# A change to a kernel

A Trainium2 kernel in raw Bass. Each change is traced through the code before it is run; then its result is given, and at the end why.

## The inputs

From the reference program:

~~~python
D_MODEL = 1024
BATCH = 1
SEQ = 512
DEPTH = 2
N_A = (DEPTH + 1) // 2
N_B = DEPTH - N_A
GLA_HEADS = 4
QK_DIM = D_MODEL // 2
V_DIM = D_MODEL
DK = QK_DIM // GLA_HEADS
DV = V_DIM // GLA_HEADS
GATE_RANK = 16
GATE_NORMALIZER = 16.0
CHUNK = 64
A_IN_DIM = 2 * QK_DIM + V_DIM + GATE_RANK + V_DIM
SB_HEADS = 16
SB_HEAD_DIM = D_MODEL // SB_HEADS
SB_DIM = SB_HEADS * SB_HEAD_DIM
Q_BLOCK = 128
N_GROUPS = 4
EXPERTS_PER_GROUP = 4
N_EXPERTS = N_GROUPS * EXPERTS_PER_GROUP
TOP_K = 2
D_EXPERT = D_MODEL // 2
RMS_EPS = 1e-6
kernel_name = "yoco_gla_stickbreaking_hmoe"
_drawn_inputs = setup_inputs
def setup_inputs(seed: int = 0) -> dict:
    key = jax.random.key(seed)
    ks = iter(jax.random.split(key, 32))
    f32 = jnp.float32
    def nrm(shape, scale):
        return jax.random.normal(next(ks), shape, f32) * scale
    def gain(shape):
        return 1.0 + 0.01 * jax.random.normal(next(ks), shape, f32)
    D = D_MODEL
    return {
        "x": jax.random.normal(next(ks), (BATCH, SEQ, D), f32),
        "a_norm": gain((N_A, D)),
        "a_w_in": nrm((N_A, D, A_IN_DIM), D ** -0.5),
        "a_w_gk2": nrm((N_A, GATE_RANK, QK_DIM), GATE_RANK ** -0.5),
        "a_b_gk2": nrm((N_A, QK_DIM), 0.01),
        "a_o_norm": gain((N_A, DV)),
        "a_w_out": nrm((N_A, V_DIM, D), V_DIM ** -0.5),
        "kv_norm": gain((D,)),
        "w_kv": nrm((D, 2 * SB_DIM), D ** -0.5),
        "b_norm": gain((N_B, D)),
        "b_w_q": nrm((N_B, D, SB_DIM), D ** -0.5),
        "b_w_out": nrm((N_B, SB_DIM, D), SB_DIM ** -0.5),
        "m_norm": gain((DEPTH, D)),
        "m_w_group": nrm((DEPTH, D, N_GROUPS), D ** -0.5),
        "m_b_group": nrm((DEPTH, N_GROUPS), 0.01),
        "m_w_expert": nrm((DEPTH, D, N_EXPERTS), D ** -0.5),
        "m_b_expert": nrm((DEPTH, N_EXPERTS), 0.01),
        "m_w_gate": nrm((DEPTH, N_EXPERTS, D, D_EXPERT), D ** -0.5),
        "m_w_up": nrm((DEPTH, N_EXPERTS, D, D_EXPERT), D ** -0.5),
        "m_w_down": nrm((DEPTH, N_EXPERTS, D_EXPERT, D), D_EXPERT ** -0.5),
        "final_norm": gain((D,)),
    }
def setup_inputs(seed=0):
    import zlib
    import numpy as np
    out = dict(_drawn_inputs(seed))
    spreads = {}
    factors = {'a_b_gk2': 3.748,
     'kv_norm': 4.57,
     'b_norm': 7.94,
     'm_b_group': 2.79,
     'm_b_expert': 3.998,
     'final_norm': 5.898}
    for name, (base, spread) in spreads.items():
        noise = np.random.default_rng([zlib.crc32(name.encode()), seed]).standard_normal(out[name].shape)
        drawn = base * np.exp(spread * noise) if base else spread * noise
        out[name] = __import__('jax').numpy.asarray(drawn.astype(out[name].dtype))
    for name, factor in factors.items():
        out[name] = (out[name] * factor).astype(out[name].dtype)
    return out
~~~

## The kernel

This version passes the check below. Parts that the changes do not touch are left out, as marked.

~~~python
from contextlib import ExitStack
import concourse.bass as bass
import numpy as np
from concourse import mybir
F32 = mybir.dt.float32
F32R = mybir.dt.float32r
BF16 = mybir.dt.bfloat16
I32 = mybir.dt.int32
U32 = mybir.dt.uint32
ALU = mybir.AluOpType
ACT = mybir.ActivationFunctionType
AX = mybir.AxisListType
P = 128
D = 1024
T = 512
NT = T // P
KT = D // P
EPS = 1e-6
LAYERS = 2
GH, DK, DV, RANK, CHUNK = 4, 128, 256, 16, 64
GATE_NORM = 16.0
QK = GH * DK
GK0 = 2 * QK + D
G0 = GK0 + RANK
NCH = T // CHUNK
# ... lines 26 to 41 left out
BN = 512
BW = BK * BN
RAW, RAW_E = 4, 6
SPLIT, SPLIT_E = 2, 4
A_BLOCKS = 16
E_BLOCKS = 6
L_BLOCKS = A_BLOCKS + NE * E_BLOCKS
# ... lines 49 to 53 left out
        for ins in instructions:
# ... lines 55 to 57 left out
def trunk(nc, x, a_norm, a_w_in, a_w_gk2, a_b_gk2, a_o_norm, a_w_out, kv_norm, w_kv, b_norm, b_w_q,
          b_w_out, m_norm, m_w_group, m_b_group, m_w_expert, m_b_expert, m_w_gate, m_w_up, m_w_down,
          final_norm, out):
    with ExitStack() as ctx:
# ... lines 62 to 68 left out
        xn = sb("xn", [P, NT, D])
        xT_hi = sb("xT_hi", [P, KT, T], F32R)
        xT_lo = sb("xT_lo", [P, KT, T], F32R)
        raw = sb("raw", [P, RAW, BW])
# ... lines 73 to 79 left out
        pad = sb("pad", [P, 14336 + DV])
# ... lines 81 to 84 left out
        before = sb("before", [P, P], BF16)
# ... lines 86 to 89 left out
        bgk = sb("bgk", [P, GH])
        r_raw = sb("r_raw", [P, LAYERS, KT, NR])
        r_bias = sb("r_bias", [P, LAYERS, NR])
        ss = sb("ss", [P, 16])
        ms = sb("ms", [P, 16])
        y0 = sb("y0", [P, 16])
        y1 = sb("y1", [P, 16])
        rstd = sb("rstd", [P, 16])
        decay = sb("decay", [P, GH, NCH])
# ... lines 99 to 104 left out
        def region(start, width):
            return pad[:, start:start + width]
        raw_slots = [raw[:, s, :] for s in range(RAW)] + [
            xn[:, 2 * s:2 * s + 2, :].rearrange("p i n -> p (i n)") for s in range(RAW_E - RAW)]
# ... lines 109 to 111 left out
        qT = region(0, 2048).rearrange("p (h t) -> p h t", h=GH)
        kT = region(2048, 2048).rearrange("p (h t) -> p h t", h=GH)
        kinv = region(4096, 2048).rearrange("p (h t) -> p h t", h=GH)
        gate = region(6144, 2048).rearrange("p (h t) -> p h t", h=GH)
        lrT = pad[0:RANK, 4096:4096 + T]
        wgk2 = pad[0:RANK, 4096 + T:4096 + 2 * T]
        v = region(8192, 4096).rearrange("p (i n) -> p i n", i=NT)
# ... lines 119 to 125 stand in the diff
        kst = region(12288, 2 * T).rearrange("p (b t) -> p b t", b=2)
        qst = [region(12288 + 2 * T, 2 * T).rearrange("p (b t) -> p b t", b=2),
               gain[:, :].rearrange("p (b t) -> p b t", b=2)]
        xnf = xn[:, :, :].rearrange("p i n -> p (i n)")
        vst = xnf[:, 2 * ZC:2 * ZC + 2 * T].rearrange("p (b i e) -> p b i e", b=2, i=NT)
        zt = [xnf[:, 0:ZC], xnf[:, ZC:2 * ZC]]
        wt = [raw[:, 0, 0:ZC], raw[:, 1, 0:ZC]]
# ... lines 133 to 136 left out
        over_raw = region(4096, BW)
        y_rows = [xn[:, i, :] for i in range(NT)] + [
# ... lines 139 to 143 left out
        diag = region(13312 + P, NT * P).rearrange("p (i t) -> p i t", i=NT)
        gain_rows = pad[0:5 * KT, 13312:13312 + P]
        free = [6144]
        def scratch(*shape):
            n = int(np.prod(shape))
            free[0] += n
            t = region(free[0] - n, n)
# ... lines 151 to 174 left out
        one16 = sb("one16", [P, NE])
        sel_b = sb("sel_b", [P, NT, NE], BF16)
        ps = ctx.enter_context(nc.psum_tensor("ps", [P, 8, 512], F32))
        psf = ps[:, :, :].rearrange("p b n -> p (b n)")
        def sems(names):
            return {n: sem(n) for n in names.split()}
        x_loaded = [sem(f"x_loaded{i}") for i in range(NT)]
# ... lines 182 to 188 stand in the diff
                 "group_diff second_diff sel_ready places_ready tokens_ready pos_ready combined z_abs L_done L_lo_done oT_lo_done")
        M = sems("gains_tr blk_used xT_tr lr_done gates_done ktok_tr att_done upd_done inter_done logits_done logits_tr "
                 "ranks_done lists_done z_done sums_done av_done")
        G = sems("consts pool_chain masked sg_ready staged gain_loaded zeroed over_ended")
        gathered = [sem(f"gathered{i}") for i in range(2 * NT)]
        def expert_sems(tag):
            names = "x_loaded0 x_loaded1 x_tr x_hi x_lo silu mul h_tr h_hi h_lo y_out y_stored turn out_seen column column_seen"
            return {n: sem(f"{tag}_{n}") for n in names.split()}
        E = expert_sems("first")
# ... lines 198 to 201 left out
        ve, se, te, ge = nc.vector, nc.scalar, nc.tensor, nc.gpsimd
        def number(c, g=0):
            return 12 * g + c
        def expert_part(c):
            return c % L_BLOCKS - A_BLOCKS, c // L_BLOCKS
        def raw_slot(c):
            e = expert_part(c)[0]
            return e % RAW_E if e >= 0 else (e + A_BLOCKS) % RAW
        def raw_loads(c, g=0):
            e, layer = expert_part(c)
            both = (NE * E_BLOCKS // RAW_E, A_BLOCKS // RAW if raw_slot(c) < RAW else 0)
            n = sum(both) * layer + (e // RAW_E + both[1] if e >= 0 else (e + A_BLOCKS) // RAW)
            return 16 * (12 // RAW_E * g + (n + 1))
        def raw_before(c):
            e = expert_part(c)[0]
            return c - (RAW_E if e >= RAW or e < RAW - A_BLOCKS else RAW)
        def split_slot(c):
            e = expert_part(c)[0]
            return e % SPLIT_E if e >= 0 else (e + A_BLOCKS) % SPLIT
        def split_before(c):
            e = expert_part(c)[0]
            return c - (SPLIT_E if e >= SPLIT or e < SPLIT - A_BLOCKS else SPLIT)
        def panel(w, col, k0):
            return w[k0 * P:(k0 + BK) * P, col:col + BN].rearrange("(k p) n -> p k n", p=P)
        a_cols = [0, QK, 2 * QK, 2 * QK + BN, G0, G0 + BN]
        halves = (0, BK)
        streams = [[panel(a_w_in[0], c, k0) for c in a_cols for k0 in halves]
                   + [panel(a_w_out[0], c, k0) for c in (0, BN) for k0 in halves],
                   [panel(w_kv, c, k0) for c in range(0, 2 * D, BN) for k0 in halves]
                   + [panel(b_w_q[0], c, k0) for c in (0, BN) for k0 in halves]
                   + [panel(b_w_out[0], c, k0) for c in (0, BN) for k0 in halves]]
        def expert_block(layer, kind, e, half):
            w = {"g": m_w_gate, "u": m_w_up, "d": m_w_down}[kind][layer]
            w = w[bass.ds(e, 1), :, :].rearrange("o k n -> (o k) n")
            if kind == "d":
                return w[:, half * BN:(half + 1) * BN].rearrange("(k p) n -> p k n", p=P)
            return w[half * BK * P:(half + 1) * BK * P, :].rearrange("(k p) n -> p k n", p=P)
        def blocks_of(layer):
            return layer * L_BLOCKS + A_BLOCKS
        PAIRS = (NE - 2) // 2
        LAST = 4 + E_BLOCKS * (NE - 2)
        def panel_banks(p):
# ... lines 244 to 249 stand in the diff
            elif event % 2:
                eng.wait_ge(V["h_added"], NT * (event // 2) + i + 1)
            else:
                eng.wait_ge(V["combined"], 2 * NT * (event // 2 - 1) + 2 * (i + 1))
        pool_engine = nc.gpsimd
        def over_loop(eng, layer, tile):
            eng.wait_ge(V["pos_ready"], layer + 1)
# ... lines 257 to 262 left out
            if eng.engine != pool_engine.engine:
                eng.wait_ge(G["over_ended"], layer + 1)
        @block.sync
        def _(sp):
            def load(src, c, g=0):
                if raw_before(c) >= 0:
                    sp.wait_ge(V["lo_done"], number(raw_before(c) + 1, g))
                sp.dma_start(raw_slots[raw_slot(c)].rearrange("p (k n) -> p k n", k=BK),
                             src).then_inc(raw_loaded[raw_slot(c)], 16)
            for i in range(NT):
                sp.dma_start(h[:, i, :], x[0, i * P:(i + 1) * P, :]).then_inc(x_loaded[i], 16)
# ... lines 274 to 279 stand in the diff
                    if layer and n == 0:
                        sp.wait_ge(M["av_done"], SH)
                    load(expert_block(layer, kind, 0, half), B + n)
                sp.wait_ge(A["rows_stored"], 16 * NT * (layer + 1))
                for half in (0, 1):
                    load(expert_block(layer, "g", 1, half), B + 4 + half)
                sp.wait_ge(E["x_loaded0"], 16 * (8 * layer + 1))
                def step(e, c, g=0, last=False):
                    for n, (kind, d) in enumerate((("u", 0), ("d", -1), ("d", 0) if last else ("g", 1))):
                        for half in (0, 1):
                            load(expert_block(layer, kind, e + d, half), c + 2 * n + half, g)
                with sp.Fori(0, PAIRS) as g:
                    for k in range(2):
                        step(2 * g + (k + 1), B + 6 + E_BLOCKS * k, g)
                step(NE - 1, B + LAST + 2, last=True)
            for i in range(NT):
                sp.wait_ge(V["xn_ready"], NT * 2 + i + 1)
                sp.dma_start(out[0, i * P:(i + 1) * P, :], xn[:, i, :]).then_inc(out_stored, 16)
            sp.wait_ge(out_stored, 16 * NT)
        @block.scalar
        def _(act):
            def split(c, g=0):
                act.wait_ge(raw_loaded[raw_slot(c)], raw_loads(c, g))
                if split_before(c) >= 0:
                    act.wait_ge(M["blk_used"], number(split_before(c) + 1, g))
                se.copy(hi_slots[split_slot(c)], raw_slots[raw_slot(c)]).then_inc(A["hi_done"], 1)
# ... lines 306 to 313 left out
                router_loads += [(r_raw[:, l, :, 0:NG], m_w_group[l].rearrange("(k p) n -> p k n", p=P)),
                                 (r_raw[:, l, :, NG:NR], m_w_expert[l].rearrange("(k p) n -> p k n", p=P)),
                                 (r_bias[:, l, 0:NG], m_b_group[l].partition_broadcast(P)),
                                 (r_bias[:, l, NG:NR], m_b_expert[l].partition_broadcast(P))]
            def load_small(pairs, done):
                with nc.allow_non_contiguous_dma(reason="512 gate biases and 20 router columns a row"):
                    for dst, src in pairs:
# ... lines 321 to 332 stand in the diff
                    if event == 0 and i == NT - 1:
# ... lines 334 to 340 stand in the diff
                    if gain_no is None:
                        se.copy(xT_hi[:, k, :], ps[:, k % 4, :]).then_inc(A["xT_hi_done"], 1)
                    else:
                        n = KT * gain_no + k
                        se.activation(xT_hi[:, k, :], ps[:, k % 4, :], ACT.Copy,
                                      scale=gainT[:, n:n + 1]).then_inc(A["xT_hi_done"], 1)
            def panel_out(p, last_block, dst, func=ACT.Copy, scale=1.0):
                act.wait_ge(M["blk_used"], last_block + 1)
                se.activation(dst, ps[:, panel_banks(p), :], func, scale=scale).then_inc(A["panel_out"], 1)
            LN_EXP = "natural_log_exp_and_others"
            se.preload_act_table_set(LN_EXP)
            norm_squares(0)
            act.wait_ge(A["small_loaded"], 16 * SMALL)
            se.copy(lr_hi, lr_raw[:, :, :]).then_inc(A["lr_hi_done"], 1)
# ... lines 355 to 359 left out
            se.activation(cum, cum, ACT.Exp, scale=-1.0).then_inc(A["gate_ln"], 1)
            act.wait_ge(A["gate_ln"], 1)
            se.activation(cum, cum, ACT.Ln, bias=1.0).then_inc(A["gate_ln"], 1)
            split(2)
            act.wait_ge(V["gate_cum"], GH)
            se.activation(gate, cum, ACT.Exp, scale=1.0 / GATE_NORM).then_inc(A["gate_exp"], 1)
            se.activation(kinv, cum, ACT.Exp, scale=-1.0 / GATE_NORM).then_inc(A["gate_exp"], 1)
            panel_out(0, 1, qT, scale=DK ** -0.5)
            split(3)
            split(4)
            panel_out(1, 3, kT)
            split(5)
            act.wait_ge(V["gate_toend"], 1)
            se.activation(gate, gate, ACT.Exp, scale=1.0 / GATE_NORM).then_inc(A["gate_exp"], 1)
            split(6)
            panel_out(2, 5, v[:, :, 0:BN])
            split(7)
# ... lines 377 to 392 stand in the diff
            def x_hi(S, i):
                for f in (0, 1):
                    act.wait_ge(S["x_tr"], 2 * i + (f + 1))
                    se.copy(xg_hi[:, 4 * f:4 * f + 4, :],
                            ps[:, 4 + f, 0:4 * CAP].rearrange("p (k c) -> p k c", k=4)).then_inc(S["x_hi"], 1)
            def silu(S, i, reuse=True):
                if reuse:
                    act.wait_ge(S["mul"], i)
                se.activation(sil, ps[0:CAP, 0, :], ACT.Silu).then_inc(S["silu"], 1)
            def h_hi(S, i):
                act.wait_ge(S["h_tr"], i + 1)
                se.copy(ht_hi, ps[:, 6, 0:BK * CAP].rearrange("p (k c) -> p k c", k=BK)).then_inc(S["h_hi"], 1)
            def y_out(S, i, reuse=True):
                if reuse:
                    act.wait_ge(S["y_stored"], 16 * i)
                se.copy(y_sb, psf[0:CAP, 1024:2048]).then_inc(S["y_out"], 1)
            def experts(layer):
# ... lines 410 to 443 left out
                def tile(j):
# ... lines 445 to 447 left out
                    for b, (kind, half) in enumerate((k, f) for k in "gud" for f in (0, 1)):
# ... lines 449 to 455 left out
                        se.copy(w_hi[:, b % SPLIT, :], over_raw).then_inc(W["hi"], 1)
# ... lines 457 to 462 left out
            def router_weights(layer):
                act.wait_ge(A["router_loaded"], 16 * len(router_loads))
                se.copy(r_hi[:, :, :], r_raw[:, layer, :, :]).then_inc(A["r_hi_done"], 1)
            def router(layer):
                act.wait_ge(M["logits_done"], layer + 1)
                se.copy(logitsT, ps[0:NR, 7, :]).then_inc(A["logits_out"], 1)
                for i in range(NT):
                    act.wait_ge(V["xn_ready"], NT * layer + i + 1)
                    act.dma_start(rows[i * P:(i + 1) * P, :], xn[:, i, :]).then_inc(A["rows_stored"], 16)
                act.wait_ge(V["group_diff"], layer + 1)
                se.activation(gd, gd, ACT.Exp).then_inc(A["group_exp"], 1)
                act.wait_ge(V["second_diff"], layer + 1)
                se.activation(ex, dd, ACT.Exp).then_inc(A["second_exp"], 1)
            se.preload_act_table_set(LN_EXP)
            router_weights(0)
            norm_squares(1)
            split(A_BLOCKS + 1)
# ... lines 480 to 484 left out
            se.preload_act_table_set(LN_EXP)
# ... lines 486 to 488 left out
            for q, dst in enumerate((kT1[:, 0:4, :], kT1[:, 4:8, :], v[:, :, 0:BN], v[:, :, BN:2 * BN])):
                split(B + 2 * q + 2)
                panel_out(8 + q, B + 2 * q + 1, dst)
                split(B + 2 * q + 3)
            transposed_hi(4, 3)
            for q in (4, 5):
                split(B + 2 * q + 2)
                panel_out(8 + q, B + 2 * q + 1, qT1[:, 4 * (q - 4):4 * (q - 3), :], scale=SD ** -0.5)
                split(B + 2 * q + 3)
            def softplus(hd, r):
                for p, cols in enumerate(ZPARTS):
                    act.wait_ge(V["z_abs"], 2 * hd + (p + 1))
                    se.activation(zt[r][:, cols], zt[r][:, cols], ACT.Exp, scale=-1.0).then_inc(A["z_exp"], 1)
                    act.wait_ge(A["z_exp"], 2 * hd + (p + 1))
                    se.activation(zt[r][:, cols], zt[r][:, cols], ACT.Ln, bias=1.0).then_inc(A["z_ln"], 1)
            def L_hi(hd, r):
                for p, cols in enumerate(ZPARTS):
                    act.wait_ge(V["L_done"], 2 * hd + (p + 1))
                    se.copy(s_hi[:, cols], zt[r][:, cols]).then_inc(A["L_hi_done"], 1)
            def weights(hd, r, reuse=True):
                if reuse:
                    act.wait_ge(M["av_done"], hd - 1)
                for p, cols in enumerate(ZPARTS):
                    act.wait_ge(M["sums_done"], 2 * hd + (p + 1))
                    se.activation(wt[r][:, cols], z_of(r)[:, cols], ACT.Exp).then_inc(A["weights_done"], 1)
            def oT_hi(q, b):
                act.wait_ge(M["av_done"], 2 * q + 2)
                se.copy(xT_hi[:, bass.ds(q, 1), :].rearrange("p o t -> p (o t)"), ps[:, 6 + b, :]).then_inc(A["oT_hi_done"], 1)
# ... lines 517 to 534 left out
            for n in range(A_BLOCKS - 2, A_BLOCKS + 1):
# ... lines 536 to 538 left out
            split(B + A_BLOCKS + 1)
# ... lines 540 to 542 left out
            se.preload_act_table_set(LN_EXP)
            norm_squares(4)
        @block.vector
        def _(dve):
            link = Chain(dve, V["dve_chain"])
            def split(c, g=0):
                dve.wait_ge(A["hi_done"], number(c + 1, g))
# ... lines 550 to 559 stand in the diff
                link(ve.tensor_tensor(o, a, b, ALU.mult))
# ... lines 561 to 567 stand in the diff
            def normed(use, tiles=range(NT)):
                dve.wait_ge(G["gain_loaded"], 16 * (use + 1))
                for i in tiles:
                    ve.scalar_tensor_tensor(xn[:, i, :], h[:, i, :], rstd[:, i:i + 1], gain[:, :],
                                            ALU.mult, ALU.mult).then_inc(V["xn_ready"], 1)
            def transposed_lo(turn, gain_no=None):
                for k in range(KT):
# ... lines 575 to 578 left out
                    else:
                        n = KT * gain_no + k
                        ve.scalar_tensor_tensor(xT_lo[:, k, :], ps[:, k % 4, :], gainT[:, n:n + 1], xT_hi[:, k, :],
                                                ALU.mult, ALU.subtract).then_inc(V["xT_lo_done"], 1)
            def add_panel(p, last_block, half):
                dve.wait_ge(M["blk_used"], last_block + 1)
                for i in range(NT):
                    d = h[:, i, half * BN:(half + 1) * BN]
                    ins = ve.tensor_tensor(d, d, ps[:, 4 * (p % 2) + i, :], ALU.add)
# ... lines 588 to 601 left out
            for i in range(GH):
                ve.tensor_scalar(gate[:, i, :], ps[:, 4 + i, :], bgk[:, i:i + 1], None, ALU.add).then_inc(V["gates_in"], 1)
            dve.wait_ge(V["gates_in"], GH)
            ve.scalar_tensor_tensor(cum, gate, -1.0, gate, ALU.mult, ALU.max).then_inc(V["gate_abs"], 1)
            dve.wait_ge(A["gate_ln"], 2)
            link(ve.scalar_tensor_tensor(gate, gate, 0.0, cum, ALU.min, ALU.subtract))
            for i in range(GH):
                ve.tensor_tensor_scan(cum[:, i, :], reset, gate[:, i, :], 0.0, ALU.mult, ALU.add).then_inc(V["gate_cum"], 1)
            split(2)
            dve.wait_ge(A["gate_exp"], 1)
            dve.wait_ge(A["panel_out"], 1)
            ve.tensor_tensor(qT, qT, gate, ALU.mult).then_inc(V["q_dec"], 1)
            by_chunk = "p h (c t) -> p (h c) t"
            gate_c, cum_c = gate.rearrange(by_chunk, t=CHUNK), cum.rearrange(by_chunk, t=CHUNK)
            link(ve.tensor_copy(decay[:, :, :].rearrange("p h c -> p (h c)").unsqueeze(2), gate_c[:, :, CHUNK - 1:CHUNK]))
            ve.tensor_tensor(gate_c, cum_c[:, :, CHUNK - 1:CHUNK].broadcast_to([P, GH * NCH, CHUNK]), cum_c,
                             ALU.subtract).then_inc(V["gate_toend"], 1)
            split(3)
            split(4)
            dve.wait_ge(A["gate_exp"], 2)
            dve.wait_ge(A["panel_out"], 2)
            ve.tensor_tensor(kinv, kT, kinv, ALU.mult).then_inc(V["k_inv"], 1)
# ... lines 624 to 633 stand in the diff
                    dve.wait_ge(M["inter_done"], c - 1)
                u = psf[:, 1024 * (c % 2):1024 * (c % 2) + 1024].rearrange("p (h e) -> p h e", h=GH)
                s0, s1 = state[:, c % 2], state[:, (c + 1) % 2]
                if c == 0:
                    ve.tensor_copy(s1, u).then_inc(V["state_done"], GH)
                else:
                    dve.wait_ge(V["state_done"], GH * c)
# ... lines 641 to 662 stand in the diff
            split(15)
            split(16)
            add_panel(7, 15, 1)
            def x_lo(S, i):
                for f in (0, 1):
                    dve.wait_ge(S["x_hi"], 2 * i + (f + 1))
                    ve.tensor_tensor(xg_lo[:, 4 * f:4 * f + 4, :],
                                     ps[:, 4 + f, 0:4 * CAP].rearrange("p (k c) -> p k c", k=4),
                                     xg_hi[:, 4 * f:4 * f + 4, :], ALU.subtract).then_inc(S["x_lo"], 1)
            def mul(S, i, reuse=True):
# ... lines 673 to 675 left out
                ve.tensor_tensor(hid, sil, ps[0:CAP, 1, :], ALU.mult).then_inc(S["mul"], 1)
# ... lines 677 to 721 left out
            def router_weights(layer):
                dve.wait_ge(A["r_hi_done"], layer + 1)
                ve.tensor_tensor(r_lo[:, :, :], r_raw[:, layer, :, :], r_hi[:, :, :], ALU.subtract).then_inc(V["r_lo_done"], 1)
            def router(layer):
# ... lines 726 to 728 left out
                link(tt(lg, ps[:, 6, 0:NT * NR].rearrange("p (i e) -> p i e", i=NT),
                        r_bias[:, layer, :].unsqueeze(1).broadcast_to([P, NT, NR]), ALU.add))
                lgg = lg[:, :, 0:NG]
                link(red(gm, lgg, AX.X, ALU.max))
                tt(gd, lgg, over4(gm, NG), ALU.subtract).then_inc(V["group_diff"], 1)
                link(tt(geq, lgg, over4(gm, NG), ALU.is_equal))
                link(tt(gv, geq, desc4[:, :].unsqueeze(1).broadcast_to([P, NT, NG]), ALU.mult))
                link(red(gvm, gv, AX.X, ALU.max))
# ... lines 737 to 741 left out
                link(ts(gneg, goh, 1e30, -1e30, ALU.mult, ALU.add),
                     *[tt(by_group(em, i), lg[:, i, NG:NR].rearrange("p (g e) -> p g e", g=NG), each_expert(goh, i), ALU.mult)
                       for i in range(NT)])
                link(*[tt(by_group(em, i), by_group(em, i), each_expert(gneg, i), ALU.add) for i in range(NT)])
                def first_max(src, k):
                    one_hot = oh[:, k, :].rearrange("p (i e) -> p i e", i=NT)
                    link(red(m12[:, k, :], src, AX.X, ALU.max))
                    link(tt(eq, src, over4(m12[:, k, :], NE), ALU.is_equal))
                    link(tt(ev, eq, per_expert(desc16[:, :]), ALU.mult))
                    link(red(evm[:, k, :], ev, AX.X, ALU.max))
# ... lines 752 to 754 left out
                link(stt(em2, oh1, -2e30, em, ALU.mult, ALU.add))
                oh2 = first_max(em2, 1)
                tt(sel_b[:, :, :], oh1, oh2, ALU.add).then_inc(V["sel_ready"], 1)
# ... lines 758 to 762 left out
                link(ve.tensor_copy(cnt, ps[:, 5, NT * NE:(NT + 1) * NE]),
                     tt(tmp_rank.rearrange(by_choice, k=2), oh, rank_e.unsqueeze(1).broadcast_to([P, 2, NT * NE]), ALU.mult))
                link(red(rank_k, tmp_rank, AX.X, ALU.add),
                     tt(cnt_over, cnt.unsqueeze(2).broadcast_to([P, NE, STEPS_OVER]),
                        caps[:, :].unsqueeze(1).broadcast_to([P, NE, STEPS_OVER]), ALU.is_gt))
                link(red(ovn, cnt_over, AX.X, ALU.add),
                     tt(rank_over, rank_k.unsqueeze(2).broadcast_to([P, 2 * NT, STEPS_OVER]),
                        caps[:, :].unsqueeze(1).broadcast_to([P, 2 * NT, STEPS_OVER]), ALU.is_ge))
                link(ve.tensor_tensor_scan(ovend, one16[:, :], ovn, 0.0, ALU.mult, ALU.add),
                     red(o_k, rank_over, AX.X, ALU.add),
                     ts(e_k, evm.rearrange("p k i -> p (k i)"), -1.0, float(NE), ALU.mult, ALU.add))
                link(tt(ovbase, ovend, ovn, ALU.subtract),
                     stt(row_k, o_k, -float(CAP), rank_k, ALU.mult, ALU.add),
                     ts(step_k, o_k, 0.0, None, ALU.is_gt))
                link(tt(tmp_base, oh_k, ovbase.unsqueeze(1).broadcast_to([P, 2 * NT, NE]), ALU.mult),
                     tt(at_row, index[:, :].unsqueeze(1).broadcast_to([P, 2 * NT, CAP]),
                        row_k.unsqueeze(2).broadcast_to([P, 2 * NT, CAP]), ALU.is_equal))
                link(red(base_k, tmp_base, AX.X, ALU.add))
                link(tt(base_k, base_k, o_k, ALU.add))
                link(stt(base_k, base_k, float(NE - 1), e_k, ALU.add, ALU.subtract))
                link(tt(base_k, base_k, step_k, ALU.mult))
                link(tt(tile_k, base_k, e_k, ALU.add))
                link(tt(at_tile, index[:, 0:TILES].unsqueeze(1).broadcast_to([P, 2 * NT, TILES]),
                        tile_k.unsqueeze(2).broadcast_to([P, 2 * NT, TILES]), ALU.is_equal))
                for k in range(2):
                    half = slice(NT * k, NT * (k + 1))
                    tt(at_tile_t[:, half, :], at_tile[:, half, :],
                       token_id[:, :].unsqueeze(2).broadcast_to([P, NT, TILES]), ALU.mult).then_inc(V["places_ready"], 1)
                link(stt(p_k, tile_k, float(CAP), row_k, ALU.mult, ALU.add),
# ... lines 792 to 795 left out
                link(red(over_f[:, 0:MAX_OVER], over_cmp, AX.X, ALU.add),
# ... lines 797 to 800 left out
                dve.wait_ge(A["group_exp"], layer + 1)
                dve.wait_ge(A["second_exp"], layer + 1)
                link(red(gs, gd, AX.X, ALU.add),
                     ts(denom, ex, 1.0, None, ALU.add))
                link(ve.reciprocal(gw, gs),
                     ve.reciprocal(rs, denom))
                link(tt(w12[:, 0, :], rs, gw, ALU.mult))
                link(tt(w12[:, 1, :], w12[:, 0, :], ex, ALU.mult))
            def combine(layer):
                for i in range(NT):
                    for k in range(2):
# ... lines 812 to 815 left out
                        ve.scalar_tensor_tensor(h[:, i, :], y_rows[n], w12[:, k, i:i + 1], h[:, i, :],
                                                ALU.mult, ALU.add).then_inc(V["combined"], 1)
# ... lines 818 to 836 left out
            def log_om(hd, r):
# ... lines 838 to 841 left out
                for p, cols in enumerate(ZPARTS):
                    dve.wait_ge(A["z_ln"], 2 * hd + (p + 1))
                    ve.scalar_tensor_tensor(zt[r][:, cols], z_of(r)[:, cols], 0.0, zt[r][:, cols], ALU.max,
                                            ALU.add).then_inc(V["L_done"], 1)
            def L_lo(hd, r):
                for p, cols in enumerate(ZPARTS):
                    dve.wait_ge(A["L_hi_done"], 2 * hd + (p + 1))
# ... lines 849 to 886 left out
        def _(pe):
# ... lines 888 to 891 left out
            def transposed(turn, event=None, use=lambda k: None):
                if event is not None:
                    pe.wait_ge(V["diag_ready"], NT * (event + 1))
                for k in range(KT):
                    if k >= 4:
                        pe.wait_ge(V["xT_lo_done"], KT * turn + k - 3)
                    for i in range(NT):
                        o, cols = ps[:, k % 4, P * i:P * (i + 1)], slice(P * k, P * (k + 1))
                        if event is None:
                            ins = te.transpose(o, xn[:, i, cols], ident[:, :])
# ... lines 902 to 909 left out
            def dense(p, c, feature_major):
                for n in (0, 1):
                    pe.wait_ge(V["lo_done"], c + n + 1)
                    for kk in range(BK):
                        k = BK * n + kk
                        for j in range(4):
                            part = slice(P * j, P * (j + 1))
                            wide = slice(BN * kk, BN * (kk + 1))
                            cols = slice(BN * kk + P * j, BN * kk + P * (j + 1))
                            o = ps[:, 4 * (p % 2) + j, :]
                            s = split_slot(c + n)
                            if feature_major:
                                ops = w_hi[:, s, cols], w_lo[:, s, cols], xT_hi[:, k, :], xT_lo[:, k, :]
                            else:
                                ops = xT_hi[:, k, part], xT_lo[:, k, part], w_hi[:, s, wide], w_lo[:, s, wide]
                            ins = three(o, *ops, start=k == 0, stop=k == KT - 1)
                    ins.then_inc(M["blk_used"], 1)
            pe.wait_ge(G["consts"], 1)
# ... lines 928 to 938 left out
            for i in range(GH):
                ins = te.matmul(ps[:, 4 + i, :], wgk2[:, DK * i:DK * (i + 1)], lrT, start=True, stop=True)
            ins.then_inc(M["gates_done"], 1)
            dense(0, 0, True)
            pe.wait_ge(V["gates_in"], GH)
            dense(1, 2, True)
            pe.wait_ge(A["panel_out"], 1)
# ... lines 946 to 964 stand in the diff
            for i in range(NT):
                for c in (2 * i, 2 * i + 1):
                    if c == NCH - 1:
                        continue
                    if c >= 2:
                        pe.wait_ge(V["state_done"], GH * (c - 1))
                    rows = slice(CHUNK * (c % 2), CHUNK * (c % 2 + 1))
                    for j in range(GH):
                        a = 1024 * (c % 2) + DV * j
                        ins = te.matmul(psf[:, a:a + DV], ktok[rows, i, DK * j:DK * (j + 1)],
# ... lines 975 to 981 stand in the diff
                for j in range(GH):
                    te.matmul(psf[:, o0 + DV * j:o0 + DV * (j + 1)], att[:, i, P * j:P * (j + 1)],
                              v[:, i, DV * j:DV * (j + 1)], start=j % 2 == 0, stop=True, skip_group_check=True)
                for c in (2 * i, 2 * i + 1):
                    if c == 0:
                        continue
                    pe.wait_ge(V["state_done"], GH * c)
                    rows = slice(CHUNK * (c % 2), CHUNK * (c % 2 + 1))
                    for j in range(GH):
                        ins = te.matmul(psf[rows, o0 + DV * j:o0 + DV * (j + 1)],
# ... lines 992 to 1000 stand in the diff
            dense(7, 14, False)
            def x_transposed(S, i, slot, loads, reuse=True):
                pe.wait_ge((S["x_loaded0"], S["x_loaded1"])[slot], 16 * loads)
                for f in (0, 1):
                    if reuse:
                        pe.wait_ge(S["x_lo"], 2 * i + (f - 1))
# ... lines 1007 to 1010 left out
            def up_block(which, half, slot, used):
                for kk in range(BK):
                    k = BK * half + kk
                    wide = slice(BN * kk, BN * (kk + 1))
# ... lines 1015 to 1017 left out
            def down_block(half, slot, used):
                for kk in range(BK):
                    wide = slice(BN * kk, BN * (kk + 1))
# ... lines 1021 to 1030 left out
            def experts(layer):
                B, I = blocks_of(layer), NE * layer
                first_load = 8 * layer + 1
                def up(i, c, g=0, reuse=True):
                    pe.wait_ge(E["x_lo"], 2 * i + 2)
                    for n in range(4):
# ... lines 1037 to 1040 left out
                        pe.wait_ge(V["lo_done"], number(c + n + 1, g))
                        up_block(n // 2, n % 2, split_slot(c + n), M["blk_used"])
                def down(i, c, g=0):
                    pe.wait_ge(E["h_lo"], i + 1)
                    for n in range(2):
                        pe.wait_ge(V["lo_done"], number(c + n + 1, g))
# ... lines 1047 to 1111 left out
            dense(8, B, True)
            dense(9, B + 2, True)
            pe.wait_ge(A["panel_out"], 7)
            dense(10, B + 4, False)
            pe.wait_ge(A["panel_out"], 8)
            dense(11, B + 6, False)
            pe.wait_ge(A["panel_out"], 9)
            transposed(4, 2)
            dense(12, B + 8, True)
            pe.wait_ge(A["panel_out"], 10)
            dense(13, B + 10, True)
            def scores(hd, r, b, pair, reuse=True):
                pe.wait_ge(G["staged"], 4 * pair + 3)
# ... lines 1125 to 1145 left out
            def values(hd, r, b, pair, reuse=True):
                pe.wait_ge(A["weights_done"], 2 * hd + 2)
                pe.wait_ge(G["staged"], 4 * pair + 4)
# ... lines 1149 to 1171 left out
            dense(14, B + 12, False)
            dense(15, B + 14, False)
# ... lines 1174 to 1178 left out
        def _(pool):
            link = Chain(pool, G["pool_chain"])
            gains = [m_norm[0], m_norm[1], final_norm]
            def load_gain(use):
                if use:
                    pool.wait_ge(V["xn_ready"], NT * use)
                pool.dma_start(gain[:, :], gains[use].partition_broadcast(P)).then_inc(G["gain_loaded"], 16)
            ge.memset(zeros[:, :], 0.0)
            def select(dst, src, op, fill, step, channel, base=0):
                return ge.affine_select(out=dst, in_=src, compare_op=op, fill=fill, base=base,
                                        pattern=[[step, dst.shape[-1]]], channel_multiplier=channel)
            for t, val in ((ident, 0.0), (ident_b, 0.0), (neg_mask, 0.0), (before, 1.0), (ones_b, 1.0), (one16, 1.0)):
                ge.memset(t[:, :], val)
            ge.memset(neg_tri[:, :].bitcast(F32), -1.0)
            ge.memset(neg_one[:, :].bitcast(F32), -1.0)
            ge.memset(parity[:, :], 0.0)
            link(ge.memset(reset, 1.0))
            link(ge.memset(parity[0:SD, 0:1], 1.0))
            link(ge.memset(parity[SD:P, 1:2], 1.0))
# ... lines 1198 to 1201 left out
            select(neg_tri[:, :], neg_tri[:, :].bitcast(F32), ALU.is_ge, 0.0, -1, 1)
            ge.memset(reset.rearrange("p (c t) -> p c t", t=CHUNK)[:, :, 0:1], 0.0)
            for t, step, base, channel in ((desc4, -1, NG, 0), (desc16, -1, NE, 0), (caps, CAP, CAP, 0),
                                           (index, 1, 0, 0), (token_id, P, 0, 1)):
                last = ge.iota(t[:, :], pattern=[[step, t.shape[-1]]], base=base, channel_multiplier=channel,
                               allow_small_or_imprecise_dtypes=True)
            last.then_inc(G["consts"], 1)
            load_gain(0)
            pool.wait_ge(A["panel_out"], 1)
            zero_row = zeros[0:CAP, :].unsqueeze(1).broadcast_to([CAP, D // 256, 256])
# ... lines 1212 to 1223 stand in the diff
            def experts(layer):
                I = NE * layer
                def gather(S, column, slot):
                    pool.indirect_dma_start(out=xg[:, slot, :], out_offset=None, in_=rows,
                                            in_offset=bass.IndirectOffsetOnAxis(ap=column, axis=0)).then_inc((S["x_loaded0"], S["x_loaded1"])[slot], 16)
                def column_copy(S, tile, slot):
                    ge.tensor_copy(token_now[:, slot:slot + 1], token[:, bass.ds(tile, 1)]).then_inc(S["column"], 1)
# ... lines 1231 to 1265 left out
                pool.sem_inc(G["over_ended"], 1)
# ... lines 1267 to 1272 left out
            pool.wait_ge(A["panel_out"], 12)
            def stage_qk(q, b):
                ge.tensor_copy(kst[:, b, :], kT1[:, bass.ds(q, 1), :].rearrange("p o t -> p (o t)")).then_inc(G["staged"], 1)
                for r in range(2):
                    ge.tensor_tensor(qst[r][:, b, :], qT1[:, bass.ds(q, 1), :].rearrange("p o t -> p (o t)"),
                                     parity[:, r:r + 1].broadcast_to([P, T]), ALU.mult).then_inc(G["staged"], 1)
            def stage_v(q, b):
                ge.tensor_copy(vst[:, b, :, :], v[:, :, bass.ds(q * P, P)]).then_inc(G["staged"], 1)
# ... lines 1281 to 1308 left out
~~~

## The check

Each version is built for the chip and then run in the instruction-level simulator with its race detector on. The run must end, and the outputs must be finite and agree with the reference within bounds. A version can fail by a data race, a semaphore race, a deadlock, NaN or inf, wrong values, a read of memory that it has not written, or a refusal by the build. The simulator fills memory that was never written with NaN and refuses most reads of bytes that still belong to an earlier tile. The race detector takes semaphore waits and drains, with what follows from them, as order. Queue order serves between TensorE's matmuls and transposes, except in the row-tile case below; on another engine it does not order a compute instruction's write after an earlier compute instruction's read, whatever the distance. It also counts as data races, when nothing orders them, two engines on one PSUM bank and 32-partition quadrant, reads included; two matmuls from different row tiles of one tiling mode into one bank and quadrant; and two Pool instructions in which different Q7 cores both read or both write the same 16 partitions, the cores being counted from each operand's start partition. A wait on an engine's compute instruction covers its earlier compute instructions. Most reads of SBUF or PSUM bytes last written under another tensor's name are refused, padding included.

## Change 1, to the kernel above

~~~diff
--- before.py
+++ after.py
@@ -119,7 +119,7 @@
         state = region(12288, 2048).rearrange("p (b h e) -> p b h e", b=2, h=GH)
         reset = region(12288, T)
         onorm = region(14336, DV)
-        sg = region(0, 4096).rearrange("p (i n) -> p i n", i=NT)
+        sg = raw[:, 2:4, :].rearrange("p s n -> p (s n)").rearrange("p (i n) -> p i n", i=NT)
         cum = xn[:, 0:2, :].rearrange("p a (b t) -> p (a b) t", b=2)
         kT1 = region(0, 4096).rearrange("p (q t) -> p q t", q=KT)
         qT1 = region(4096, 4096).rearrange("p (q t) -> p q t", q=KT)
@@ -182,7 +182,7 @@
         raw_loaded = [sem(f"raw_loaded{i}") for i in range(RAW_E)]
         out_stored = sem("out_stored")
         A = sems("small_loaded hi_done act_chain ssq_done rs_first xT_hi_done panel_out lr_hi_done "
-                 "gate_ln gate_exp ktok_out o_out r_hi_done group_exp second_exp z_exp z_ln L_hi_done "
+                 "gate_ln gate_exp ktok_out o_out o_squared r_hi_done group_exp second_exp z_exp z_ln L_hi_done "
                  "weights_done oT_hi_done logits_out router_loaded rows_stored")
         V = sems("lo_done dve_chain gains_out ms_ready diag_ready xn_ready xT_lo_done h_added lr_lo_done lr_out gates_in "
                  "gate_abs gate_cum q_dec k_inv gate_toend k_toend att_out state_done og_ready r_lo_done "
@@ -244,6 +244,9 @@
             return slice(4 * (p % 2), 4 * (p % 2) + 4)
         def z_of(r):
             return psf[:, 1536 * r:1536 * r + ZC]
+        def o_of(i):
+            return psf[:, 2048 + 1024 * (i % 2):3072 + 1024 * (i % 2)]
+        O_NORMS = [(0, GH * (NT - 1)), (GH * (NT - 1), GH * NT)]
         def wait_h(eng, event, i):
             if event == 0:
                 eng.wait_ge(x_loaded[i], 16)
@@ -274,6 +277,8 @@
             sp.wait_ge(A["small_loaded"], 16 * SMALL)
             for layer in range(LAYERS):
                 for n, src in enumerate(streams[layer]):
+                    if layer == 0 and n == A_BLOCKS - 2:
+                        sp.wait_ge(V["og_ready"], NT)
                     load(src, layer * L_BLOCKS + n)
                 B = blocks_of(layer)
                 for n, (kind, half) in enumerate((k, f) for k in "gu" for f in (0, 1)):
@@ -321,12 +326,12 @@
                         act.dma_start(dst, src).then_inc(done, 16)
             load_small(loads, A["small_loaded"])
             norms = [0]
-            def rsqrt_first(width):
+            def rsqrt_first(first, last):
                 norms[0] += 1
                 act.wait_ge(V["ms_ready"], norms[0])
-                se.activation(y1[:, 0:width], ms[:, 0:width], ACT.Ln).then_inc(A["act_chain"], 1)
+                se.activation(y1[:, first:last], ms[:, first:last], ACT.Ln).then_inc(A["act_chain"], 1)
                 act.wait_ge(A["act_chain"], norms[0])
-                se.activation(y0[:, 0:width], y1[:, 0:width], ACT.Exp, scale=-0.5).then_inc(A["rs_first"], 1)
+                se.activation(y0[:, first:last], y1[:, first:last], ACT.Exp, scale=-0.5).then_inc(A["rs_first"], 1)
             def norm_squares(event):
                 for i in range(NT):
                     wait_h(act, event, i)
@@ -334,7 +339,7 @@
                         act.wait_ge(V["gains_out"], 1)
                     se.activation(psf[:, D * i:D * (i + 1)], h[:, i, :], ACT.Square,
                                   accum_out=ss[:, i:i + 1]).then_inc(A["ssq_done"], 1)
-                rsqrt_first(NT)
+                rsqrt_first(0, NT)
             def transposed_hi(turn, gain_no=None):
                 for k in range(KT):
                     act.wait_ge(M["xT_tr"], KT * turn + k + 1)
@@ -377,16 +382,28 @@
             split(8)
             panel_out(3, 7, v[:, :, BN:2 * BN])
             split(9)
+            split(10)
+            split(11)
+            act.wait_ge(V["lo_done"], 12)
+            panel_out(4, 9, sg[:, :, 0:BN], ACT.Silu)
+            split(12)
+            panel_out(5, 11, sg[:, :, BN:2 * BN], ACT.Silu)
+            split(13)
+            se.preload_act_table_set(LN_EXP)
             act.wait_ge(M["ktok_tr"], 1)
             se.copy(gate, ps[:, 0:4, :]).then_inc(A["ktok_out"], 1)
             for i in range(NT):
                 act.wait_ge(M["inter_done"], 2 * i + 1)
-                se.copy(xn[:, i, :], psf[:, 2048 + 1024 * (i % 2):3072 + 1024 * (i % 2)]).then_inc(A["o_out"], 1)
-            rsqrt_first(NT * GH)
-            for p in (4, 5):
-                split(2 * p + 2)
-                panel_out(p, 2 * p + 1, sg[:, :, (p - 4) * BN:(p - 3) * BN], ACT.Silu)
-                split(2 * p + 3)
+                o = o_of(i)
+                if i < NT - 1:
+                    se.copy(xn[:, i, :], o).then_inc(A["o_out"], 1)
+                if i >= 2:
+                    act.wait_ge(A["o_squared"], GH * (i - 1))
+                for j in range(GH):
+                    se.activation(kinv[:, 2 * (i % 2) + j // 2, DV * (j % 2):DV * (j % 2 + 1)], o[:, DV * j:DV * (j + 1)], ACT.Square,
+                                  accum_out=ss[:, GH * i + j:GH * i + j + 1]).then_inc(A["o_squared"], 1)
+                if i >= NT - 2:
+                    rsqrt_first(*O_NORMS[i - (NT - 2)])
             transposed_hi(1)
             for n in range(A_BLOCKS - 2, A_BLOCKS + 1):
                 split(n)
@@ -550,10 +567,10 @@
                 ve.tensor_tensor(lo_slots[split_slot(c)], raw_slots[raw_slot(c)], hi_slots[split_slot(c)],
                                  ALU.subtract).then_inc(V["lo_done"], 1)
             norms = [0]
-            def refine(width):
+            def refine(first, last):
                 norms[0] += 1
                 dve.wait_ge(A["rs_first"], norms[0])
-                a, b, m, o = (t[:, 0:width] for t in (y0, y1, ms, rstd))
+                a, b, m, o = (t[:, first:last] for t in (y0, y1, ms, rstd))
                 link(ve.tensor_tensor(b, a, a, ALU.mult))
                 link(ve.tensor_tensor(b, b, m, ALU.mult))
                 link(ve.tensor_scalar(b, b, -0.5, 1.5, ALU.mult, ALU.add))
@@ -561,7 +578,7 @@
             def norm_scale(event):
                 dve.wait_ge(A["ssq_done"], NT * (event + 1))
                 ve.tensor_scalar(ms[:, 0:NT], ss[:, 0:NT], 1.0 / D, EPS, ALU.mult, ALU.add).then_inc(V["ms_ready"], 1)
-                refine(NT)
+                refine(0, NT)
             def diagonals():
                 for i in range(NT):
                     ve.tensor_scalar(diag[:, i, :], ident[:, :], rstd[:, i:i + 1], None, ALU.mult).then_inc(V["diag_ready"], 1)
@@ -624,10 +641,11 @@
             split(5)
             dve.wait_ge(A["gate_exp"], 3)
             ve.tensor_tensor(kT, kT, gate, ALU.mult).then_inc(V["k_toend"], 1)
-            for n in range(6, 10):
+            for n in range(6, 14):
                 split(n)
-            dve.wait_ge(M["att_done"], 1)
-            ve.tensor_copy(kT, ps[:, 4:8, :]).then_inc(V["att_out"], 1)
+            for i in range(NT):
+                dve.wait_ge(M["att_done"], i + 1)
+                ve.tensor_copy(kT[:, i, :], ps[:, 4 + i, :]).then_inc(V["att_out"], 1)
             for c in range(NCH - 1):
                 dve.wait_ge(M["upd_done"], c + 1)
                 if c >= 2:
@@ -641,22 +659,20 @@
                     for i in range(GH):
                         ve.scalar_tensor_tensor(s1[:, i, :], s0[:, i, :], decay[:, i, c:c + 1], u[:, i, :],
                                                 ALU.mult, ALU.add).then_inc(V["state_done"], 1)
-            o_sq = kinv[:, 0:2, :].rearrange("p a t -> p (a t)")
-            for i in range(NT):
-                dve.wait_ge(A["o_out"], i + 1)
-                link(ve.tensor_tensor(o_sq, xn[:, i, :], xn[:, i, :], ALU.mult))
-                link(ve.tensor_reduce(ss[:, GH * i:GH * i + GH], o_sq.rearrange("p (h e) -> p h e", h=GH), AX.X, ALU.add))
-            ve.tensor_scalar(ms[:, 0:NT * GH], ss[:, 0:NT * GH], 1.0 / DV, EPS, ALU.mult, ALU.add).then_inc(V["ms_ready"], 1)
-            refine(NT * GH)
-            for n in range(10, 14):
-                split(n)
-            dve.wait_ge(G["sg_ready"], 1)
-            for i in range(NT):
+            def gated(i):
                 for j in range(GH):
                     o = xn[:, i, DV * j:DV * (j + 1)]
-                    ins = ve.scalar_tensor_tensor(o, o, rstd[:, GH * i + j:GH * i + j + 1],
+                    src = o if i < NT - 1 else o_of(i)[:, DV * j:DV * (j + 1)]
+                    ins = ve.scalar_tensor_tensor(o, src, rstd[:, GH * i + j:GH * i + j + 1],
                                                   sg[:, i, DV * j:DV * (j + 1)], ALU.mult, ALU.mult)
                 ins.then_inc(V["og_ready"], 1)
+            for (first, last), tiles in zip(O_NORMS, (range(NT - 1), (NT - 1,))):
+                dve.wait_ge(A["o_squared"], last)
+                ve.tensor_scalar(ms[:, first:last], ss[:, first:last], 1.0 / DV, EPS, ALU.mult, ALU.add).then_inc(V["ms_ready"], 1)
+                refine(first, last)
+                dve.wait_ge(G["sg_ready"], 1)
+                for i in tiles:
+                    gated(i)
             transposed_lo(1)
             split(14)
             add_panel(6, 13, 0)
@@ -946,19 +962,23 @@
             dense(2, 4, False)
             pe.wait_ge(A["panel_out"], 2)
             dense(3, 6, False)
+            pe.wait_ge(A["panel_out"], 3)
+            dense(4, 8, False)
+            pe.wait_ge(A["panel_out"], 4)
+            dense(5, 10, False)
             pe.wait_ge(V["k_toend"], 1)
-            pe.wait_ge(A["panel_out"], 3)
+            pe.wait_ge(A["panel_out"], 5)
             for i in range(NT):
                 for j in range(GH):
                     ins = te.transpose(ps[:, i, P * j:P * (j + 1)], kT[:, j, P * i:P * (i + 1)], ident[:, :])
             ins.then_inc(M["ktok_tr"], 1)
             pe.wait_ge(V["k_inv"], 1)
-            pe.wait_ge(A["panel_out"], 4)
+            pe.wait_ge(A["panel_out"], 6)
             for i in range(NT):
                 for j in range(GH):
                     t = slice(P * i, P * (i + 1))
                     ins = te.matmul(ps[:, 4 + i, P * j:P * (j + 1)], kinv[:, j, t], qT[:, j, t], start=True, stop=True)
-            ins.then_inc(M["att_done"], 1)
+                ins.then_inc(M["att_done"], 1)
             ktok = gate
             att = kT
             pe.wait_ge(A["ktok_out"], 1)
@@ -975,7 +995,8 @@
                                         v[rows, i, DV * j:DV * (j + 1)], start=True, stop=True)
                     ins.then_inc(M["upd_done"], 1)
                 if i == 0:
-                    pe.wait_ge(G["masked"], 2)
+                    pe.wait_ge(V["att_out"], NT)
+                pe.wait_ge(G["masked"], 2 * i + 2)
                 if i >= 2:
                     pe.wait_ge(A["o_out"], i - 1)
                 o0 = 2048 + 1024 * (i % 2)
@@ -992,9 +1013,6 @@
                                         qT[:, j, CHUNK * c:CHUNK * (c + 1)], state[:, c % 2, j, :],
                                         start=False, stop=True, skip_group_check=True)
                     ins.then_inc(M["inter_done"], 1)
-            dense(4, 8, False)
-            pe.wait_ge(A["o_out"], NT)
-            dense(5, 10, False)
             pe.wait_ge(V["og_ready"], NT)
             transposed(1)
             dense(6, 12, False)
@@ -1212,12 +1230,13 @@
             with pool.Fori(0, MAX_OVER) as i:
                 pool.dma_start(table[bass.ds((i + NE) * CAP, CAP), :].rearrange("p (r n) -> p r n", n=256),
                                zero_row).then_inc(G["zeroed"], 16)
-            pool.wait_ge(V["att_out"], 1)
-            att3 = kT.rearrange("p h t -> p (h t)").rearrange("p (a q) -> p a q", q=P)
-            ge.affine_select(out=att3, in_=att3, compare_op=ALU.is_ge, fill=0.0, base=0,
-                             pattern=[[0, NT * GH], [1, P]], channel_multiplier=-1).then_inc(G["masked"], 1)
-            pool.wait_ge(G["masked"], 1)
-            ge.memset(att3[0:CHUNK, :, CHUNK:P], 0.0).then_inc(G["masked"], 1)
+            for i in range(NT):
+                pool.wait_ge(V["att_out"], i + 1)
+                att = kT[:, i, :].rearrange("p (a q) -> p a q", q=P)
+                ge.affine_select(out=att, in_=att, compare_op=ALU.is_ge, fill=0.0, base=0,
+                                 pattern=[[0, GH], [1, P]], channel_multiplier=-1).then_inc(G["masked"], 1)
+                pool.wait_ge(G["masked"], 2 * i + 1)
+                ge.memset(att[0:CHUNK, :, CHUNK:P], 0.0).then_inc(G["masked"], 1)
             pool.wait_ge(A["panel_out"], 6)
             sg3 = sg.rearrange("p i (j e) -> p (i j) e", e=DV)
             ge.tensor_tensor(sg3, sg3, onorm.unsqueeze(1).broadcast_to([P, NT * GH, DV]), ALU.mult).then_inc(G["sg_ready"], 1)
~~~

### Trace

1. The hunks, in order.
- `sg` moves from `region(0, 4096)` to `raw[:, 2:4, :]`.
- Semaphore `o_squared` is added.
- `o_of(i)` names banks 4-5 or 6-7, and `O_NORMS` is (0,12),(12,16).
- Sync waits `og_ready` >= 4 before block 14.
- `rsqrt_first` takes a column range.
- ScalarE runs splits 10-13 and panels 4, 5 earlier. It copies o only for i<3 and squares each head from PSUM into `kinv`, with sums into `ss`.
- VectorE `refine` takes a range.
- VectorE splits 6-13 early, and `att_out` becomes four increments.
- VectorE's own squares go, and `gated(i)` runs in two parts, with tile 3 read from PSUM.
- TensorE runs dense 4 and 5 before the transposes, and `att_done` becomes four increments.
- TensorE waits `att_out` 4 and `masked` 2i+2, and the later dense 4/5 with their `o_out` NT wait go.
- Pool masks tile by tile.

2. `sg` in raw: BK is 4 (`halves = (0, BK)` over KT = 8), so BW = 2048, and two slots hold 4096 = 4 x 1024 columns. Layer 0 block c uses slot c % 4, so slots 2 and 3 last hold blocks 10 and 11. Can Silu overwrite them too soon? `act.wait_ge(V["lo_done"], 12)` precedes `panel_out(4, 9, ...)`. VectorE's twelfth subtract itself waited `hi_done` 12, so both engines' reads are finished. Blocks 12 and 13 go to slots 0 and 1. Block 14 (slot 2) waits `og_ready` 4, after the last read of `sg`. The move holds.

3. Does the new order of the splits block? split(10) needs `blk_used` 9, which is block 8 in dense(4). split(11) needs 10, split(12) 11, split(13) 12. TensorE's dense(4, 8) needs `panel_out` 3 and `lo_done` 9, 10; both come from ScalarE's splits 8 and 9, issued before split(10). dense(5, 10) needs `panel_out` 4 (banks 4-7 emptied of panel 3) and `lo_done` 12. VectorE reaches splits 10-13 directly after `k_toend`. Panel 5 waits `blk_used` 12. No cycle appears.

4. Transposes to banks 0-3 wait `panel_out` 5, after panel 4 is read out. The att matmuls in banks 4-7 wait `panel_out` 6, after panel 5 is read out. VectorE copies bank 4+i after `att_done` i+1 while TensorE writes bank 5+i, which is a different bank. The copy overwrites `kT[:, i, :]`, whose transposes precede the att matmuls on TensorE, so `att_done` covers them. Pool's affine_select on tile i waits `att_out` i+1, and its memset waits `masked` 2i+1. TensorE waits `att_out` 4 before its first o write, so banks 4-7 are read out. These close.

5. `kinv` as square output: for i = 0, rows 0,1; i = 1, rows 2,3; i = 2, rows 0,1 again. The att matmuls read `kinv`, and `inter_done` >= 1 comes from a later TensorE instruction, so they are covered. Reuse at i = 2 waits `o_squared` 4, and at i = 3 waits 8, so the earlier squares are finished. `ss` columns reach 4*3+3 = 15 of 16. ScalarE may read PSUM and write SBUF. All fine.

6. Norm chain: VectorE waits `o_squared` 12, writes `ms` 0:12 and increments `ms_ready`. ScalarE, after its i = 2 squares, calls `rsqrt_first(0, 12)`. VectorE must first finish the state loop to c = 6. TensorE's update 6 is issued in its i = 3 trip, before that trip's `o_out` >= 2 wait, and `o_out` is already at 3. No cycle. The second part uses columns 12:16, disjoint. `gated(3)` reads banks 6-7 after `o_squared` 16, when ScalarE's reads are complete and TensorE waits at `og_ready` 4.

7. Now the o banks. Who frees banks 4-5 for i = 2? TensorE's lines are `if i >= 2: pe.wait_ge(A["o_out"], i - 1)`, then matmuls into `o0 = 2048 + 1024 * (i % 2)`. At i = 2 the wait is `o_out` >= 1. ScalarE's i = 0 trip is `se.copy(xn[:, i, :], o).then_inc(A["o_out"], 1)` and then four squares reading `o[:, DV * j:DV * (j + 1)]` from banks 4-5, which increment `o_squared`. `o_out` = 1 fires when the copy is complete; the four squares come after it in ScalarE's queue.

8. Could another wait cover these squares? TensorE's other waits before the i = 2 o matmuls are `state_done` 12 for its second update (c = 5), and `masked` 6. `state_done` comes from VectorE, which in that loop waits only `upd_done`, `inter_done` and `state_done`, all from TensorE or itself. `masked` comes from Pool through `att_out`. `ktok_out` is earlier than the squares. Nothing on TensorE waits `o_squared`, directly or through another engine, at this point.

9. At i = 3 the wait is `o_out` >= 2. It covers copy 1 and the squares of i = 0, but not the squares of i = 1, which read banks 6-7 while TensorE writes there with `start=j % 2 == 0`. The removed `o_out` NT wait does not bear on this. Formerly the copy was the only PSUM reader, so `o_out` sufficed. Now each trip has a later reader on the same bank and all four quadrants. The Trainium skill's PSUM page says that TensorE writing and ScalarE reading one bank and quadrant together raises a collision, with no arbitration by hardware.

10. Weighing: steps 2 to 6 give no hang, no unwritten read and no illegal operand. Steps 7 to 9 give a PSUM write not ordered after ScalarE's square reads, for tile 0 against tile 2 and tile 1 against tile 3. The missing order is there on every schedule, since no semaphore path exists; actual corruption depends on timing. The forecast is that the race detector reports TensorE's o matmul against the Square read.

Verdict before the run: it fails with a data race (chance of passing: 4 in 100).

### Result

The version failed with a data race.

~~~text
PsumBankConflict: PSUM bank conflict (core 0): PE WRITE(ps) and the earlier Activation READ(ps) both use PSUM bank 4, partitions 0-31, and nothing orders them: the earlier instruction is Activation instruction #61 and engine PE is only synchronized with Activation instructions through #59.
Prior Instruction I-509 : ACT Activation out=[dt.float32@pad_set+4352:[[14592, 128], [1, 256]], dt.float32@ss_set+1:[[16, 128], [1, 1]]] in=[dt.float32@ps_set+2304:[[4096, 128], [1, 256]], 0, 1, 0] func=ActivationFunctionType.Square  update:S[o_squared]++1
Current Instruction I-3843 :  PE Matmult wait:S[o_out]>=1 out=[dt.float32@ps_set+2048:[[4096, 128], [1, 256]]] in=[dt.float32@pad_set+10240:[[14592, 128], [1, 256]], dt.float32@pad_set+3072:[[14592, 128], [1, 128]]] start_tensor_calc=True stop_tensor_calc=True tile_size=(128, 128) tile_position=(0, 0) 
~~~

## Trying a fix

Step 7, with step 9 for `i = 3`: Activation #59 is tile 0's copy, and #61 (`ss_set+1`, `ps_set+2304`) its head-1 Square. PE's I-3843 waits only `o_out` >= 1. TensorE must wait for `o_squared`, `GH * (i - 1)`, at both reuses of the banks.

~~~diff
--- before.py
+++ after.py
@@ -999,5 +999,5 @@
                 pe.wait_ge(G["masked"], 2 * i + 2)
                 if i >= 2:
-                    pe.wait_ge(A["o_out"], i - 1)
+                    pe.wait_ge(A["o_squared"], GH * (i - 1))
                 o0 = 2048 + 1024 * (i % 2)
                 for j in range(GH):
~~~

At `i = 2` the count 4 covers tile 0's squares and the copy before them; at `i = 3` the count 8 does so for tile 1. ScalarE issues both groups before `rsqrt_first(0, 12)`, needing only `inter_done` 1 and 3, so no cycle forms. `o_squared` is raised by one engine in order. What remains is a second fault behind the first, in the split norm or left-out lines; the printed orders look closed. Chance of passing: 88 in 100.

The patched version passed the check.

The run confirms that waiting for tile 0's squares removes the reported conflict and that the new waits, 4 and 8, cause no deadlock; the patched version was not run on a chip. It does not test the `i = 3` wait alone. The patch cures the fault and gives up no part of the change. In the printed lines nothing waits on `o_out` any more, so its increment could go if no left-out line waits on it.

## Why change 1 failed

The deciding rule is in the check and in the Trainium skill's PSUM page: a TensorE write and a ScalarE access to one bank and quadrant must be ordered. That page says an overlap raises `PSUM_COLLISION` and mostly corrupts the read, so a chip is exposed whenever they overlap; not run there.

Before the change VectorE squared `xn` in SBUF, and the copy's own increment freed the banks.

The trace in hindsight. The forecast of the trace was right; steps 7 and 8 decided it, on the same pair as the message.

Step 8, "`state_done` 12 for its second update (c = 5)", is false: `GH * (c - 1)` is 16 at c = 5, and 12 belongs to c = 4.

Step 3, "both come from ScalarE's splits 8 and 9", is false if it takes in `panel_out` 3, which comes from `panel_out(2, 5, ...)`; `lo_done` 9 and 10 are raised by VectorE after those splits.

In the same step, "directly after `k_toend`" passes over splits 6 to 9, which VectorE's loop `for n in range(6, 14)` runs before 10-13. None of this changes the finding. The tile 1 against tile 3 pair of step 9 follows from the same printed lines, though the message does not name it; the patched version waits 8 there. Its passing run shows no deadlock in the reordered panels and splits, which it keeps.

To carry over. When a change adds another reader of a PSUM tile after the instruction whose semaphore frees its banks, check that the next access by another engine to those banks and quadrants is ordered after every reader, by a wait that counts the reader's own increment or that of a later compute instruction or drain of its engine.
